# A change to a kernel

A Trainium2 kernel in Tile. Each change is traced through the code before it is run; then its result is given, and at the end why.

## The inputs

From the reference program:

~~~python
D_MODEL = 1024
BATCH = 1
SEQ = 512
DEPTH = 1
HEAD_DIM = 64
D_MIX = D_MODEL
RG_WIDTH = 3 * D_MIX // 8
HG_WIDTH = 3 * D_MIX // 8
SC_WIDTH = D_MIX - RG_WIDTH - HG_WIDTH
RG_HEADS = RG_WIDTH // HEAD_DIM
HG_HEADS = HG_WIDTH // HEAD_DIM
RG_CONV = 4
SC_CONV = 3
FFN_CONV = 3
RG_C = 8.0
HG_CHUNK = 64
D_FF = 2816
PLE_DIM = 256
EPS = 1e-6
PROJ_SIZES = [RG_WIDTH, RG_WIDTH,
              HG_WIDTH, HG_WIDTH, HG_WIDTH, HG_WIDTH,
              SC_WIDTH, SC_WIDTH, SC_WIDTH]
N_PROJ = sum(PROJ_SIZES)
PROJ_SPLITS = [int(s) for s in np.cumsum(PROJ_SIZES)[:-1]]
CHUNK = 64
Q_BLOCK = 128
NORM_EPS = 1e-6
MLA_HEADS = 8
MLA_Q_RANK = 384
MLA_KV_RANK = 256
MLA_NOPE = 64
MLA_ROPE = 32
MLA_QK_DIM = MLA_NOPE + MLA_ROPE
MLA_V = 64
ROPE_THETA = 10000.0
FOX_HEADS = 8
FOX_HEAD_DIM = 64
FOX_WIDTH = FOX_HEADS * FOX_HEAD_DIM
SSM_HEADS = 16
SSM_HEAD_DIM = 64
SSM_INNER = SSM_HEADS * SSM_HEAD_DIM
SSM_GROUPS = 2
SSM_STATE = 128
SSM_CONV = 4
N_BRANCH = 3
def setup_inputs(seed=0):
    out = dict(first_inputs(seed))
    for name, value in second_inputs(seed + 1).items():
        if name != "x":
            out[name + "_2"] = value
    return out
def setup_inputs(seed=0):
    import zlib
    import numpy as np
    out = dict(_drawn_inputs(seed))
    spreads = {}
    factors = {'rg_b_r': 8.0,
     'rg_b_i': 8.0,
     'mix_out_gain': 3.052,
     'norm_ffn_gain': 3.954,
     'norm_mix_g_2': 3.354,
     'b_gate_2': 8.0,
     'mla_q_norm_g_2': 8.0,
     'mla_kv_norm_g_2': 8.0,
     'mla_q_gain_2': 8.0,
     'mla_k_gain_2': 8.0,
     'fox_q_gain_2': 8.0,
     'fox_k_gain_2': 8.0,
     'ssm_conv_b_2': 22.966,
     'ssm_D_2': 200.0,
     'ssm_norm_g_2': 18.958,
     'norm_ffn_g_2': 12.221,
     'ffn_conv_b_2': 23.913}
    for name, (base, spread) in spreads.items():
        noise = np.random.default_rng([zlib.crc32(name.encode()), seed]).standard_normal(out[name].shape)
        drawn = base * np.exp(spread * noise) if base else spread * noise
        out[name] = __import__('jax').numpy.asarray(drawn.astype(out[name].dtype))
    for name, factor in factors.items():
        out[name] = (out[name] * factor).astype(out[name].dtype)
    return out
~~~

## The kernel

This version passes the check below. Parts that the changes do not touch are left out, as marked.

~~~python
from contextlib import ExitStack
import numpy as np
import concourse.bass as bass
import concourse.tile as tile
from concourse import mybir
F32 = mybir.dt.float32
F32R = mybir.dt.float32r
BF16 = mybir.dt.bfloat16
I32 = mybir.dt.int32
U32 = mybir.dt.uint32
AF = mybir.ActivationFunctionType
ALU = mybir.AluOpType
AX = mybir.AxisListType
PSUM = bass.MemoryType.PSUM
P = 128
T = 512
D = 1024
KD = D // P
NF = 22
EPS = 1e-6
def _fm(w, cols):
    k = w.shape[0] // P
    return np.stack([np.ascontiguousarray(w[:, c].reshape(k, P, len(c)).transpose(1, 0, 2)).reshape(P, -1) for c in cols])
def _tiles(lo, n):
    return [np.arange(lo + P * i, lo + P * (i + 1)) for i in range(n)]
def _col(v):
    return np.ascontiguousarray(v.reshape(-1, P).T)
class Cols:
    def __init__(self):
        self.parts, self.at, self.n = [], {}, 0
    def add(self, name, a):
        a = np.asarray(a)
        if a.shape[0] < P:
            a = np.concatenate([a, np.zeros((P - a.shape[0],) + a.shape[1:], a.dtype)])
        self.at[name] = (self.n, a.shape[1])
        self.parts.append(a)
        self.n += a.shape[1]
    def array(self):
        return np.ascontiguousarray(np.concatenate(self.parts, axis=1))
# ... lines 40 to 48 left out
        seg = np.arange(64 // m)
# ... lines 50 to 84 left out
    a["wz"] = _fm(w, _tiles(1152, 3) + _tiles(768, 3) + _tiles(0, 3) + _tiles(384, 3) + _tiles(1920, 3)
                  + _tiles(2304, 2) + _tiles(2560, 2) + _tiles(2816, 2))
# ... lines 87 to 93 left out
    a["wo1"] = _fm(g["w_out"][0], _tiles(0, 8))
# ... lines 95 to 138 left out
class Net:
    def __init__(self, ctx, tc, io, cat, pat, out, dumps=None):
        self.ctx, self.tc, self.nc, self.io, self.cat, self.pat, self.out = ctx, tc, tc.nc, io, cat, pat, out
        self.dumps = dumps if dumps is not None else {}
        self.n = 0
        nc = self.nc
        self.const = ctx.enter_context(tc.tile_pool(name="const", bufs=1))
        self.wp = ctx.enter_context(tc.tile_pool(name="w", bufs=2))
        self.sm = ctx.enter_context(tc.tile_pool(name="sm", bufs=8))
        self.xg = ctx.enter_context(tc.tile_pool(name="xg", bufs=8))
        self.dram = ctx.enter_context(tc.tile_pool(name="dram", bufs=1, space=bass.MemoryType.DRAM))
        self.cst = self.const.tile([P, io["consts"].shape[1]], F32, name="cst")
        self.pv = self.const.tile([P, io["pv"].shape[1]], F32, name="pv")
    def nm(self, s):
        self.n += 1
        return f"{s}_{self.n}"
    def pool(self, es, name, side=None, space=None):
        kw = {"space": space} if space else {}
        cm = self.tc.tile_pool(name=name, bufs=1, reuse_waits="tile", **kw)
        if side is None:
            return es.enter_context(cm)
        with self.tc.using_default_side(side):
            return es.enter_context(cm)
    def k(self, name, j=None, n=1):
        o, w = self.cat[name]
        return self.cst[:, o:o + w] if j is None else self.cst[:, o + j:o + j + n]
    def p(self, name, j=None, n=1):
        o, w = self.pat[name]
        return self.pv[:, o:o + w] if j is None else self.pv[:, o + j:o + j + n]
    def dump(self, name, ap):
        if name in self.dumps:
            self.nc.sync.dma_start(self.dumps[name], ap)
    def psums(self, es, **bufs):
        self.ps = self.pool(es, self.nm("ps"), space=PSUM)
        self.banks = bufs
    def psum(self, tag, shape=None):
        return self.ps.tile(shape or [P, T], F32, tag=tag, bufs=self.banks[tag], name=self.nm(tag))
    def small(self, n, tag, keep=False, dt=F32):
        if keep:
            return self.const.tile([P, n], dt, name=self.nm(tag))
        c, b = next((c, b) for c, b in ((32, 16), (96, 8), (256, 3)) if n <= c)
        return self.sm.tile([P, c], dt, tag=f"s{c}", name=self.nm(tag), bufs=b)[:, :n]
    def t(self, pool, tag, bufs, dt=F32, shape=None):
        return pool.tile(shape or [P, T], dt, tag=tag, name=self.nm(tag), bufs=bufs)
    def weights(self, src, n):
        nc = self.nc
        raw = self.wp.tile([P, 1024], F32, tag="raw", name=self.nm("raw"), bufs=3)
        hi = self.wp.tile([P, 1024], F32R, tag="whi", name=self.nm("whi"))
        lo = self.wp.tile([P, 1024], F32R, tag="wlo", name=self.nm("wlo"))
        nc.sync.dma_start(raw[:, :n], src)
        nc.scalar.copy(hi[:, :n], raw[:, :n])
        nc.vector.tensor_tensor(lo[:, :n], raw[:, :n], hi[:, :n].bitcast(F32), ALU.subtract)
        return hi, lo
    def mm3(self, out, lhs, rhs, start, stop):
        m = self.nc.tensor.matmul
        m(out, lhs[0], rhs[0], start=start, stop=False)
        m(out, lhs[0], rhs[1], start=False, stop=False)
        m(out, lhs[1], rhs[0], start=False, stop=stop)
    def proj(self, wsrc, xs):
        n = len(xs)
        hi, lo = self.weights(wsrc, n * P)
        acc = self.psum("mm")
        for k in range(n):
            s = slice(k * P, (k + 1) * P)
            self.mm3(acc, (hi[:, s], lo[:, s]), xs[k], k == 0, k == n - 1)
        return acc
    def proj_tok(self, w, kc, width, xs):
        m = self.nc.tensor.matmul
        accs = [self.psum(t) for t in ("mm", "mm", "mm", "sc")]
        n = len(xs)
        for k0 in range(0, n, kc):
            k1 = min(n, k0 + kc)
            hi, lo = self.weights(w[:, k0 * width:k1 * width], (k1 - k0) * width)
            for c in range(4):
                t = slice(c * P, (c + 1) * P)
                o = accs[c][:, :width]
                for k in range(k0, k1):
                    s = slice((k - k0) * width, (k - k0 + 1) * width)
                    xh, xl = xs[k]
                    m(o, xh[:, t], hi[:, s], start=(k == 0), stop=False)
                    m(o, xl[:, t], hi[:, s], start=False, stop=False)
                    m(o, xh[:, t], lo[:, s], start=False, stop=(k == n - 1))
        return accs
    def split(self, pool, src, gain, tag, bufs):
        nc = self.nc
        hi = self.t(pool, tag + "h", bufs, F32R)
        lo = self.t(pool, tag + "l", bufs, F32R)
        if gain is None:
            nc.scalar.copy(hi, src)
            nc.vector.tensor_tensor(lo, src, hi.bitcast(F32), ALU.subtract)
        else:
            nc.scalar.activation(hi, src, AF.Copy, scale=gain)
            nc.vector.scalar_tensor_tensor(lo, src, gain, hi.bitcast(F32), ALU.mult, ALU.subtract)
        return hi, lo
    def rsqrt(self, v, w, keep=False):
        nc = self.nc
# ... lines 235 to 245 left out
        return r
    def mean_rs(self, ps, w, n, keep=False):
        v = self.small(w, "nv")
        self.nc.vector.tensor_scalar(v, ps, 1.0 / n, EPS, ALU.mult, ALU.add)
        return self.rsqrt(v, w, keep)
    def colsum(self, ssqs, w=1, rhs=None):
        rhs = self.k("ones", 0) if rhs is None else rhs
        ps = self.psum("st")
        for c in range(4):
            for i, s in enumerate(ssqs):
                self.nc.tensor.matmul(ps[:, c * w:(c + 1) * w], s[:, c * P:(c + 1) * P], rhs,
                                      start=(i == 0), stop=(i == len(ssqs) - 1))
        return ps[:, :4 * w]
    def row(self, rs, pool, tag, bufs):
        ps = self.psum("st")
        for c in range(4):
            self.nc.tensor.matmul(ps[:, c * P:(c + 1) * P], rs[:, c:c + 1].to_broadcast([P, P]), self.k("ident"),
                                  start=True, stop=True)
        r = self.t(pool, tag, bufs)
        self.nc.scalar.copy(r, ps)
        return r
    def sumsq(self, pool, tag, bufs, xs, gains=None):
        nc = self.nc
        accs = []
        for k, x in enumerate(xs):
            s = self.t(pool, tag, bufs)
            nc.scalar.activation(s, x, AF.Square, scale=1.0 if gains is None else gains[k])
            if k < 2:
                accs.append(s)
            else:
                eng = nc.gpsimd if k % 2 == 0 else nc.vector
                eng.tensor_tensor(accs[k % 2], accs[k % 2], s, ALU.add)
        return accs
    def scaled(self, pool, acc, row, tag, bufs):
        t = self.t(pool, tag, bufs)
        self.nc.vector.tensor_tensor(t, acc, row, ALU.mult)
        return t
    def conv(self, pool, z, taps, bias, tag, bufs):
        nc = self.nc
        c = self.t(pool, tag, bufs)
        if bias is None:
            nc.scalar.activation(c, z, AF.Copy, scale=taps[-1])
        else:
            nc.scalar.activation(c, z, AF.Identity, scale=taps[-1], bias=bias)
        for d in range(1, len(taps)):
            nc.vector.scalar_tensor_tensor(c[:, d:], z[:, :T - d], taps[-1 - d], c[:, d:], ALU.mult, ALU.add)
        return c
    def head_rs(self, pool, tag, bufs, y):
        nc = self.nc
        sq = self.t(pool, tag, bufs)
        nc.scalar.activation(sq, y, AF.Square)
        rs = self.mean_rs(self.colsum([sq], 2, self.k("sel2")), 8, 64)
        rep = self.t(pool, tag, bufs, shape=[P, 8, 64])
        nc.gpsimd.tensor_copy(rep, rs.unsqueeze(2).to_broadcast([P, 8, 64]))
        ps = self.psum("st")
        for c in range(4):
            nc.tensor.matmul(ps[:, c * P:(c + 1) * P], rep[:, 2 * c:2 * c + 2, :].rearrange("p h d -> p (h d)"),
                             self.k("ident"), start=True, stop=True)
        return ps
    def log1p_exp(self, x, w, o):
        nc = self.nc
        e = self.small(w, "sp_e")
        nc.scalar.activation(e, x, AF.Abs)
        nc.scalar.activation(e, e, AF.Exp, scale=-1.0)
        q = self.small(w, "sp_q")
        nc.vector.tensor_scalar(q, e, 2.0, None, ALU.add)
        nc.vector.reciprocal(q, q)
        nc.vector.tensor_tensor(q, e, q, ALU.mult)
        nc.vector.tensor_tensor(e, q, q, ALU.mult)
        s = self.small(w, "sp_s")
        nc.vector.tensor_scalar(s, e, 1.0 / 17, 1.0 / 15, ALU.mult, ALU.add)
        for n in (13, 11, 9, 7, 5, 3, 1):
            nc.vector.tensor_tensor(s, s, e, ALU.mult)
            nc.vector.tensor_scalar(s, s, 1.0 / n, None, ALU.add)
        nc.vector.tensor_tensor(s, s, q, ALU.mult)
        nc.vector.tensor_scalar(q, x, -1.0, 0.0, ALU.mult, ALU.max)
        nc.vector.scalar_tensor_tensor(o, s, 2.0, q, ALU.mult, ALU.add)
    def residual(self, w, ys):
        for f in range(KD):
            acc = self.proj(w[f], ys)
            self.nc.vector.tensor_tensor(self.x[f], self.x[f], acc, ALU.add)
    def run(self):
        nc, io = self.nc, self.io
        xres = ExitStack()
        with ExitStack() as es:
            self.psums(es, mm=3, sc=2, st=2, ov=1)
            self.mixers1(es, xres)
        self.x4 = [self.dram.tile([P, T], F32, name=f"x4_{k}") for k in range(KD)]
        with ExitStack() as es:
            self.psums(es, mm=6, st=2)
            tp = self.pool(es, "f1")
            self.ffn(tp, self.xg, io["wu1"], io["wd1"], "g_ffn", "f1_cw", None)
            self.ple(tp)
            self.bridge(tp)
        xres.close()
        xres = ExitStack()
        with ExitStack() as es:
            self.psums(es, mm=3, sc=2, st=2, ov=1)
            self.mixers2(es, xres)
        with ExitStack() as es:
            self.psums(es, mm=6, st=2)
            tp = self.pool(es, "f2")
            self.ffn(tp, tp, io["wu2"], io["wd2"], "g_ffn2", "f2_cw", "f2_cb", out=True)
        xres.close()
    def load_x(self, es, src):
        xp = self.pool(es, self.nm("xres"), "right")
        self.x = []
        for k in range(KD):
            x = self.t(xp, "x", KD)
            self.nc.sync.dma_start(x, src[k])
            self.x.append(x)
    MB = 13
    def mixers1(self, es, xres):
        nc, io = self.nc, self.io
        yp = self.pool(es, "y1")
        inner = ExitStack()
        tp = self.pool(inner, "m1")
        t_ = lambda: self.t(tp, "t", self.MB)
        h_ = lambda: self.t(tp, "h", 12)
        x0 = []
        for k in range(KD):
            x = self.t(yp, "yh", 8)
            nc.sync.dma_start(x, io["xT"][k])
            x0.append(x)
            if k == 0:
                nc.scalar.dma_start(self.pv, io["pv"])
                nc.scalar.dma_start(self.cst, io["consts"])
        xs = [self.split(self.xg, x0[k], self.p("g_mix", k), "xg", 8) for k in range(KD)]
        rs = self.mean_rs(self.colsum(self.sumsq(tp, "t", self.MB, x0)), 4, D, True)
        row = self.row(rs, tp, "row", 1)
        lbr = self.p("hg_lb")
        e = self.small(3, "lb_e")
        nc.vector.tensor_tensor(e, lbr, lbr, ALU.subtract)
        nc.scalar.activation(e, e, AF.Exp)
        d = self.small(3, "lb_d")
        nc.vector.reciprocal(d, e)
        nc.vector.tensor_tensor(e, e, d, ALU.mult)
# ... lines 383 to 386 left out
        qd = tp.tile([P, 2, T], F32, name="qd")
        qh = [tp.tile([P, 4, 2, 64], F32, name=f"qh{i}") for i in range(3)]
        q128 = tp.tile([P, 2, 2, P], F32, name="q128")
        q256 = tp.tile([P, 2, 256], F32, name="q256")
        for b in [qd] + qh + [q128, q256]:
            nc.gpsimd.memset(b, 0.0)
        f, kk, q = [], [], []
        for j in range(3):
            z = self.scaled(tp, self.proj(io["wz"][j], xs), row, "t", self.MB)
            s = h_()
            nc.scalar.activation(s, z, AF.Sigmoid)
            nc.vector.tensor_scalar(s, s, lb1[:, j:j + 1], lb[:, j:j + 1], ALU.mult, ALU.add)
            f.append(s)
            kt = h_()
            nc.vector.tensor_scalar(kt, s, -1.0, 1.0, ALU.mult, ALU.add)
            kk.append(kt)
        for j in range(3):
            z = self.scaled(tp, self.proj(io["wz"][3 + j], xs), row, "t", self.MB)
            s = h_()
            nc.scalar.activation(s, z, AF.Sigmoid)
            nc.gpsimd.tensor_tensor(s, s, z, ALU.mult)
            q.append(s)
        vt = tp.tile([P, 4, 384], F32, name="vt")
        accs = self.proj_tok(io["wv"], 2, 384, xs)
        for c in range(4):
            nc.scalar.activation(vt[:, c], accs[c][:, :384], AF.Copy, scale=rs[:, c:c + 1])
        o = [self.hgrn_tile(tp, h_, j, f[j], kk[j], q[j], vt, qd, qh, q128, q256) for j in range(3)]
        sp = self.small(3, "sp")
        self.log1p_exp(self.p("rg_lam"), 3, sp)
        cs = self.small(9, "cs", True)
        for i, m in enumerate((-8.0, -16.0, 8.0)):
            nc.vector.tensor_scalar(cs[:, 3 * i:3 * i + 3], sp, m, None, ALU.mult)
        wrg = [tp.tile([P, 768], F32R, name=f"wrg{i}") for i in range(2)]
        raw = self.wp.tile([P, 1024], F32, tag="raw", name="wrgr", bufs=3)[:, :768]
        nc.sync.dma_start(raw, io["wrg"])
        nc.scalar.copy(wrg[0], raw)
        nc.vector.tensor_tensor(wrg[1], raw, wrg[0].bitcast(F32), ALU.subtract)
        us, hs, y = [], [], [None] * 8
        for j in range(3):
            z = self.scaled(tp, self.proj(io["wz"][6 + j], xs), row, "t", self.MB)
            us.append(self.conv(tp, z, [self.p("rg_cw", 3 * i + j) for i in range(4)], self.p("rg_cb", j), "t", self.MB))
        for j in range(3):
            u = us[j]
            uh, ul = self.split(tp, u, None, "u", 1)
            s = slice(j * P, (j + 1) * P)
            s2 = slice(384 + j * P, 384 + (j + 1) * P)
            pr = self.psum("mm")
            self.mm3(pr, (wrg[0][:, s], wrg[1][:, s]), (uh, ul), True, True)
            r = t_()
            nc.scalar.activation(r, pr, AF.Sigmoid, bias=self.p("rg_br", j))
            pi = self.psum("mm")
            self.mm3(pi, (wrg[0][:, s2], wrg[1][:, s2]), (uh, ul), True, True)
            ig = t_()
            nc.scalar.activation(ig, pi, AF.Sigmoid, bias=self.p("rg_bi", j))
            nc.gpsimd.tensor_tensor(ig, ig, u, ALU.mult)
            th = t_()
            nc.scalar.activation(th, r, AF.Tanh, scale=cs[:, 6 + j:7 + j])
            a = t_()
            nc.scalar.activation(a, r, AF.Exp, scale=cs[:, j:j + 1])
            nc.scalar.activation(r, r, AF.Exp, scale=cs[:, 3 + j:4 + j])
            nc.vector.scalar_tensor_tensor(th, r, 1.0, th, ALU.add, ALU.mult)
            nc.scalar.activation(th, th, AF.Sqrt)
            nc.gpsimd.tensor_tensor(ig, ig, th, ALU.mult)
            h = t_()
            nc.vector.tensor_tensor_scan(h, a, ig, 0.0, ALU.mult, ALU.add)
            hs.append(h)
        for j in range(3):
            z = self.scaled(tp, self.proj(io["wz"][9 + j], xs), row, "t", self.MB)
            nc.scalar.activation(z, z, AF.Gelu_apprx_tanh)
            nc.gpsimd.tensor_tensor(hs[j], hs[j], z, ALU.mult)
            ps = self.head_rs(tp, "t", self.MB, hs[j])
            nc.vector.scalar_tensor_tensor(hs[j], hs[j], self.p("g_y", j), ps, ALU.mult, ALU.mult)
            y[j] = self.split(yp, hs[j], None, "y", 8)
        for j in range(3):
            z = self.scaled(tp, self.proj(io["wz"][12 + j], xs), row, "t", self.MB)
            s = t_()
            nc.scalar.activation(s, z, AF.Sigmoid)
            nc.gpsimd.tensor_tensor(s, s, z, ALU.mult)
            ps = self.head_rs(tp, "t", self.MB, o[j])
            nc.vector.scalar_tensor_tensor(o[j], o[j], self.p("g_y", 3 + j), ps, ALU.mult, ALU.mult)
            nc.gpsimd.tensor_tensor(o[j], o[j], s, ALU.mult)
            y[3 + j] = self.split(yp, o[j], None, "y", 8)
        for j in range(2):
            zb, zc, zv = (self.scaled(tp, self.proj(io["wz"][15 + 2 * i + j], xs), row, "t", self.MB) for i in range(3))
            nc.gpsimd.tensor_tensor(zc, zc, zv, ALU.mult)
            cv = self.conv(tp, zc, [self.p("sc_cw", 2 * i + j) for i in range(3)], None, "t", self.MB)
            nc.vector.tensor_tensor(cv, cv, zb, ALU.mult)
            ps = self.head_rs(tp, "t", self.MB, cv)
            nc.vector.scalar_tensor_tensor(cv, cv, self.p("g_y", 6 + j), ps, ALU.mult, ALU.mult)
            y[6 + j] = self.split(yp, cv, None, "y", 8)
        inner.close()
        self.load_x(xres, io["xT"])
        self.residual(io["wo1"], y)
    def hgrn_tile(self, tp, h_, j, f, k, q, vt, qd, qh, q128, q256):
        nc = self.nc
        mm = nc.tensor.matmul
        H = (slice(0, 64), slice(64, 128))
        st = self.t(tp, "st", 2, shape=[P, 4, 2, P])
        for h in range(2):
            nc.scalar.copy(qd[H[h], h, :], q[H[h], :])
        for b2 in range(2):
            ps = self.psum("sc", [P, 4, P])
            for b in (2 * b2, 2 * b2 + 1):
                mm(ps[:, 2 * (b % 2):2 * (b % 2) + 2, :], k[:, b * P:(b + 1) * P], qd[:, :, b * P:(b + 1) * P], start=True, stop=True)
            nc.vector.tensor_tensor(st[:, 2 * b2:2 * b2 + 2].rearrange("p b h t -> p (b h) t"), ps,
                                    self.k("ident").unsqueeze(1).to_broadcast([P, 4, P]), ALU.mult)
        nc.vector.tensor_tensor(q, q, f, ALU.mult)
        tot, m = f, 1
        while True:
            seg = T // (2 * m)
            qv = q.rearrange("p (s two i) -> p s two i", two=2, i=m)
            kv = k.rearrange("p (s two i) -> p s two i", two=2, i=m)
            if m <= 64:
                buf = qh[(m.bit_length() - 1 + 7 * j) % 3]
                bs = 64 // m
                for h in range(2):
                    nc.scalar.copy(buf[H[h], :, h, :].rearrange("p b (s i) -> p b s i", i=m),
                                   qv[H[h], :, 1, :].rearrange("p (b s) i -> p b s i", s=bs))
                ps = self.psum("sc", [P, 4, 2, 64])
                for b in range(4):
                    mm(ps[:, b], k[:, b * P:(b + 1) * P], buf[:, b], start=True, stop=True)
                mask = self.k(f"hm{m}").bitcast(U32)
                nc.vector.copy_predicated(
                    st.rearrange("p b h (s two i) -> p (b h) s two i", two=2, i=m)[:, :, :, 1, :],
                    mask.unsqueeze(1).unsqueeze(3).to_broadcast([P, 8, bs, m]),
                    ps.rearrange("p b h (s i) -> p (b h) s i", i=m))
            elif m == 128:
                for h in range(2):
                    nc.scalar.copy(q128[H[h], :, h, :], qv[H[h], :, 1, :])
                ps = self.psum("sc", [P, 2, 2, P])
                for b in range(2):
                    mm(ps[:, b], k[:, 2 * b * P:(2 * b + 1) * P], q128[:, b], start=True, stop=True)
                s128 = self.t(tp, "s2", 3, shape=[P, 2, 2, P])
                nc.scalar.copy(s128, ps)
            else:
                for h in range(2):
                    nc.scalar.copy(q256[H[h], h, :], q[H[h], 256:])
                s256 = []
                for b in range(2):
                    ps = self.psum("sc", [P, 2, 256])
                    mm(ps, k[:, b * P:(b + 1) * P], q256, start=True, stop=True)
                    s = self.t(tp, "s2", 3, shape=[P, 2, 256])
                    nc.scalar.copy(s, ps)
                    s256.append(s)
                break
            tv = tot.rearrange("p (s two) -> p s two", two=2)
            nc.vector.tensor_tensor(qv[:, :, 1, :], qv[:, :, 1, :], tv[:, :, 0:1].to_broadcast([P, seg, m]), ALU.mult)
            nc.vector.tensor_tensor(kv[:, :, 0, :], kv[:, :, 0, :], tv[:, :, 1:2].to_broadcast([P, seg, m]), ALU.mult)
            nt = self.small(seg, "tot")
            nc.vector.tensor_tensor(nt, tv[:, :, 0], tv[:, :, 1], ALU.mult)
            tot = nt
            m *= 2
        op = self.psum("ov")
        for h in range(2):
            v = [vt[:, c, (2 * j + h) * 64:(2 * j + h + 1) * 64] for c in range(4)]
            o = op[H[h], :]
            mm(o[:, 256:], v[0], s256[0][:, h, :], start=True, stop=False)
            mm(o[:, 256:], v[1], s256[1][:, h, :], start=False, stop=False)
            mm(o[:, 256:384], v[2], st[:, 2, h, :], start=False, stop=False)
            mm(o[:, 384:], v[2], s128[:, 1, h, :], start=False, stop=False)
            mm(o[:, 384:], v[3], st[:, 3, h, :], start=False, stop=True)
            mm(o[:, 128:256], v[0], s128[:, 0, h, :], start=True, stop=False)
            mm(o[:, 128:256], v[1], st[:, 1, h, :], start=False, stop=True)
            mm(o[:, :128], v[0], st[:, 0, h, :], start=True, stop=True)
        os = h_()
        nc.scalar.activation(os, op, AF.Copy, scale=0.125)
        return os
    def ffn(self, tp, xpool, wu, wd, gain, cw, cb, out=False):
        nc = self.nc
        xs = [self.split(xpool, self.x[k], self.p(gain, k), "xg", 8) for k in range(KD)]
        rs = self.mean_rs(self.colsum(self.sumsq(tp, "sq", 3, self.x)), 4, D, True)
        row = self.row(rs, tp, "row", 1)
        j = 0
        for g in (6, 6, 5, 5):
            acts = []
            for _ in range(g):
                cs = []
                for half in range(2):
                    z = self.scaled(tp, self.proj(wu[2 * j + half], xs), row, "z", 3)
                    i = 22 * half + j
                    cs.append(self.conv(tp, z, [self.p(cw, 44 * n + i) for n in range(3)],
                                        None if cb is None else self.p(cb, i), f"c{half}", 2))
                nc.scalar.activation(cs[0], cs[0], AF.Silu)
                nc.vector.tensor_tensor(cs[0], cs[0], cs[1], ALU.mult)
                acts.append(self.split(tp, cs[0], None, "a", 12))
                j += 1
            for f in range(KD):
                acc = self.proj(wd[f][:, (j - g) * P:j * P], acts)
                nc.vector.tensor_tensor(self.x[f], self.x[f], acc, ALU.add)
                if out and j == NF:
                    nc.sync.dma_start(self.out[f], self.x[f])
    def ple(self, tp):
        nc, io = self.nc, self.io
        xs = [self.split(tp, self.x[k], None, "a", 12) for k in range(KD)]
        pt = []
        for k in range(2):
            r = self.t(tp, "sq", 3)
            nc.sync.dma_start(r, io["pT"][k])
            pt.append(self.split(tp, r, None, "p", 2))
        for f in range(KD):
            acc = self.proj(io["wpg"][f], xs)
            s = self.t(tp, "z", 3)
            nc.scalar.activation(s, acc, AF.Sigmoid)
            acc = self.proj(io["wpp"][f], pt)
            nc.vector.tensor_tensor(s, s, acc, ALU.mult)
            nc.vector.tensor_tensor(self.x[f], self.x[f], s, ALU.add)
    def bridge(self, tp):
        nc = self.nc
        gg = self.small(KD, "gg", True)
        nc.vector.tensor_tensor(gg, self.p("g_fin"), self.p("g_mix2"), ALU.mult)
        self.xs = [self.split(self.xg, self.x[k], gg[:, k:k + 1], "xg", 8) for k in range(KD)]
        s1 = self.sumsq(tp, "sq", 3, self.x)
        s2 = self.sumsq(tp, "z", 3, self.x, [self.p("g_fin", k) for k in range(KD)])
        rs = self.mean_rs(self.colsum(s1), 4, D)
        v = self.small(4, "nv")
        nc.vector.scalar_tensor_tensor(v, self.colsum(s2), 1.0 / D, rs, ALU.mult, ALU.mult)
        nc.vector.tensor_tensor(v, v, rs, ALU.mult)
        nc.vector.tensor_scalar(v, v, EPS, None, ALU.add)
        self.ru = self.small(4, "ru", True)
        nc.vector.tensor_tensor(self.ru, rs, self.rsqrt(v, 4), ALU.mult)
        self.rurow = self.row(self.ru, self.const, "rurow", 1)
        r1 = self.row(rs, tp, "row", 1)
        for k in range(KD):
            nc.vector.scalar_tensor_tensor(self.x[k], self.x[k], self.p("g_fin", k), r1, ALU.mult, ALU.mult)
            nc.sync.dma_start(self.x4[k], self.x[k])
            self.dump(f"x{k}", self.x[k])
    ZB = 6
    def mixers2(self, es, xres):
        nc, io, xs, ru, row = self.nc, self.io, self.xs, self.ru, self.rurow
        B = self.ZB
        tp = self.pool(es, "m2")
        z_ = lambda: self.t(tp, "z", B)
        o = self.pat["rows"][0]
        R = lambda a, b: self.pv[:, o + a:o + b]
        gqr, gkr, bf, dtb, al, dd = R(0, 32), R(32, 64), R(64, 72), R(72, 88), R(88, 104), R(104, 120)
        raw = self.wp.tile([P, 1024], F32, tag="raw", name="masks", bufs=3)[:, :512]
        nc.sync.dma_start(raw, io["masks"])
        b = self.small(T, "masks", True, BF16)
        nc.vector.tensor_copy(b, raw)
        bfm = {n: b[:, P * i:P * (i + 1)] for i, n in enumerate(("causal", "late", "early", "ident"))}
        mg = [self.t(tp, "mg", 8) for _ in range(KD)]
        U = lambda: self.t(tp, "u", 2, shape=[P, 4, 1024])
        inner = ExitStack()
        ap = self.pool(inner, "att")
        lat, lrs = [], []
        for g, n, off in (("g_cq", 3, 0), ("g_ckv", 2, 3)):
            zs = [self.scaled(tp, self.proj(io["wc"][off + j], xs), row, "z", B) for j in range(n)]
            lat.append([self.split(tp, z, self.p(g, j), "y", 8) for j, z in enumerate(zs)])
            lrs.append(self.mean_rs(self.colsum(self.sumsq(tp, "z", B, zs)), 4, P * n, True))
        mu = []
        for u in range(2):
            m = U()
            accs = self.proj_tok(io["wuq"][u], 2, 384, lat[0])
            for c in range(4):
                nc.scalar.activation(m[:, c, :384], accs[c][:, :384], AF.Copy, scale=lrs[0][:, c:c + 1])
            accs = self.proj_tok(io["wukv"][u], 2, 512, lat[1])
            for c in range(4):
                nc.scalar.activation(m[:, c, 384:768].rearrange("p (h d) -> p h d", d=96)[:, :, :64],
                                     accs[c][:, :256].rearrange("p (h d) -> p h d", d=64), AF.Copy, scale=lrs[1][:, c:c + 1])
                nc.scalar.activation(m[:, c, 768:], accs[c][:, 256:], AF.Copy, scale=lrs[1][:, c:c + 1])
            mu.append(m)
# ... lines 648 to 651 left out
        def fox_proj(u):
            m = U()
            for half in range(2):
                accs = self.proj_tok(io[f"wf{u}"][half], 2, 384, xs)
                for c in range(4):
                    nc.scalar.activation(m[:, c, half * 384:half * 384 + 384], accs[c][:, :384], AF.Copy, scale=ru[:, c:c + 1])
            fu[u] = m
# ... lines 659 to 703 left out
                            nc.tensor.transpose(ps[:96, c * P:(c + 1) * P], src[:, c, 2 * hp + h], self.k("ident"))
# ... lines 705 to 724 left out
                        nc.tensor.transpose(ps[:, c * P:(c + 1) * P], m[:, c, 256 * i + hp * P:256 * i + (hp + 1) * P], self.k("ident"))
# ... lines 726 to 734 left out
        def gates(b, f, dst):
            g = self.scaled(tp, self.proj(io["wg"][8 * b + f], xs), row, "z", B)
            nc.scalar.activation(g if dst is None else dst, g, AF.Sigmoid, bias=self.p("b_gate", 8 * b + f))
            return g
        def branch(b, w, ys):
            for f in range(KD):
                g = gates(b, f, None)
                acc = self.proj(w[f], ys)
                nc.vector.tensor_tensor(g, g, acc, ALU.mult)
                nc.gpsimd.tensor_tensor(mg[f], mg[f], g, ALU.add)
# ... lines 745 to 750 left out
        ps = self.psum("st")
# ... lines 752 to 774 left out
    TB = 6
    PB = 3
    def rotate(self, x1, x2, cos, sin, n):
        nc = self.nc
        sh = [P, 4, n, 16]
        cb, sb = (a.unsqueeze(2).to_broadcast(sh) for a in (cos, sin))
        ta, tb = (self.small(n * 64, "ro").rearrange("p (c h i) -> p c h i", c=4, i=16) for _ in range(2))
        nc.vector.tensor_tensor(ta, x2, sb, ALU.mult)
        nc.vector.tensor_tensor(tb, x1, sb, ALU.mult)
        nc.vector.tensor_tensor(x1, x1, cb, ALU.mult)
        nc.vector.tensor_tensor(x2, x2, cb, ALU.mult)
        nc.vector.tensor_tensor(x1, x1, ta, ALU.subtract)
        nc.vector.tensor_tensor(x2, x2, tb, ALU.add)
    def rotary(self, tp):
# ... lines 789 to 810 left out
        pi = 3.1415925
# ... lines 812 to 816 left out
        return (a.rearrange("p (c i) -> p c i", i=16) for a in (cosT, sinT))
    def attend(self, ap, heads, kd, m, voff, mask, ys, tp):
        nc = self.nc
        ov = self.psum("ov")
# ... lines 821 to 838 left out
                    nc.tensor.transpose(pt[:, b * P:(b + 1) * P], p[:, b * P:(b + 1) * P], self.k("ident"))
# ... lines 840 to 848 left out
    def ssm(self, tp, U, spl, al, dd, between):
        nc, io, xs, ru, row = self.nc, self.io, self.xs, self.ru, self.rurow
        B = self.ZB
        mm = nc.tensor.matmul
# ... lines 853 to 855 left out
        A = self.small(16, "A")
# ... lines 857 to 860 left out
        ps = self.psum("st")
# ... lines 862 to 867 left out
        ps = self.psum("st")
# ... lines 869 to 874 left out
        ps = self.psum("st")
# ... lines 876 to 879 left out
        ard = self.dram.tile([16, T], F32, name="ard")
        nc.sync.dma_start(ard, ar)
        def chan(i, pool, tag, bufs):
            z = self.scaled(tp, self.proj(io["wx"][i], xs), row, "z", B)
            j = (i + 8) % 12
            cv = self.conv(tp, z, [self.p("s_cw", 12 * n + j) for n in range(4)], self.p("s_cb", j), "z", B)
            u = cv if pool is None else self.t(pool, tag, bufs)
            nc.scalar.activation(u, cv, AF.Silu)
            return u
        BC = [chan(i, tp, "bc", 4) for i in range(4)]
        btok = sp.tile([P, 4, 2, P], F32, name="btok")
# ... lines 891 to 894 left out
                nc.tensor.transpose(ps[:, c, :], BC[g][:, c * P:(c + 1) * P], self.k("ident"))
# ... lines 896 to 908 left out
                nc.tensor.transpose(ps[:, c, :], u[:, c * P:(c + 1) * P], self.k("ident"))
            nc.scalar.copy(xt[:, :, i * P:(i + 1) * P], ps)
        S = U()
# ... lines 912 to 972 left out
                nc.tensor.transpose(ps[:, c, :], xt[:, c, i * P:(i + 1) * P], self.k("ident"))
            yc.append(self.split(tp, ps.rearrange("p c t -> p (c t)"), self.p("g_ssm", i), "y", 8))
        return yc
def build(nc, arrays, cat, pat, out, dumps=None, **kw):
    io = {}
    for k, v in arrays.items():
        io[k] = nc.dram_tensor(f"in_{k}", v.shape, mybir.dt.from_np(v.dtype), kind="ExternalInput").ap()
    with tile.TileContext(nc, **kw) as tc:
        with ExitStack() as ctx:
            Net(ctx, tc, io, cat, pat, out, dumps).run()
    return {f"in_{k}": v for k, v in arrays.items()}
def kernel(**inputs):
    import concourse.bacc as bacc
    from concourse.bass_utils import run_bass_kernel_spmd
    arrays, cat, pat = layout(inputs)
    nc = bacc.Bacc("TRN2", target_bir_lowering=False, num_devices=1)
    out = nc.dram_tensor("out", [KD, P, T], F32, kind="ExternalOutput").ap()
    r = run_bass_kernel_spmd(nc, [build(nc, arrays, cat, pat, out)], core_ids=[0])
    return np.ascontiguousarray(r.results[0]["out"].reshape(D, T).T)[None]
~~~

## The check

Each version is built for the chip and then run in the instruction-level simulator with its race detector on. The run must end, and the outputs must be finite and agree with the reference within bounds. A version can fail by a data race, a semaphore race, a deadlock, NaN or inf, wrong values, a read of memory that it has not written, or a refusal by the build. The simulator fills memory that was never written with NaN and refuses most reads of bytes that still belong to an earlier tile. Tile gives a tile its slot at its first write; tiles of one tag take their slots in the order in which the code first writes them, while other ready work may be reordered; a deadlock over slots is found when the kernel is built.

## Change 1, to the kernel above

~~~diff
--- before.py
+++ after.py
@@ -194,13 +194,13 @@
         m(out, lhs[0], rhs[0], start=start, stop=False)
         m(out, lhs[0], rhs[1], start=False, stop=False)
         m(out, lhs[1], rhs[0], start=False, stop=stop)
-    def proj(self, wsrc, xs):
+    def proj(self, wsrc, xs, w=None, order=None):
         n = len(xs)
-        hi, lo = self.weights(wsrc, n * P)
+        hi, lo = w or self.weights(wsrc, n * P)
         acc = self.psum("mm")
-        for k in range(n):
+        for i, k in enumerate(order or range(n)):
             s = slice(k * P, (k + 1) * P)
-            self.mm3(acc, (hi[:, s], lo[:, s]), xs[k], k == 0, k == n - 1)
+            self.mm3(acc, (hi[:, s], lo[:, s]), xs[k], i == 0, i == n - 1)
         return acc
     def proj_tok(self, w, kc, width, xs):
         m = self.nc.tensor.matmul
@@ -290,18 +290,6 @@
         for d in range(1, len(taps)):
             nc.vector.scalar_tensor_tensor(c[:, d:], z[:, :T - d], taps[-1 - d], c[:, d:], ALU.mult, ALU.add)
         return c
-    def head_rs(self, pool, tag, bufs, y):
-        nc = self.nc
-        sq = self.t(pool, tag, bufs)
-        nc.scalar.activation(sq, y, AF.Square)
-        rs = self.mean_rs(self.colsum([sq], 2, self.k("sel2")), 8, 64)
-        rep = self.t(pool, tag, bufs, shape=[P, 8, 64])
-        nc.gpsimd.tensor_copy(rep, rs.unsqueeze(2).to_broadcast([P, 8, 64]))
-        ps = self.psum("st")
-        for c in range(4):
-            nc.tensor.matmul(ps[:, c * P:(c + 1) * P], rep[:, 2 * c:2 * c + 2, :].rearrange("p h d -> p (h d)"),
-                             self.k("ident"), start=True, stop=True)
-        return ps
     def log1p_exp(self, x, w, o):
         nc = self.nc
         e = self.small(w, "sp_e")
@@ -320,9 +308,9 @@
         nc.vector.tensor_tensor(s, s, q, ALU.mult)
         nc.vector.tensor_scalar(q, x, -1.0, 0.0, ALU.mult, ALU.max)
         nc.vector.scalar_tensor_tensor(o, s, 2.0, q, ALU.mult, ALU.add)
-    def residual(self, w, ys):
+    def residual(self, w, ys, order=None):
         for f in range(KD):
-            acc = self.proj(w[f], ys)
+            acc = self.proj(w[f], ys, order=order)
             self.nc.vector.tensor_tensor(self.x[f], self.x[f], acc, ALU.add)
     def run(self):
         nc, io = self.nc, self.io
@@ -361,18 +349,22 @@
         inner = ExitStack()
         tp = self.pool(inner, "m1")
         t_ = lambda: self.t(tp, "t", self.MB)
-        h_ = lambda: self.t(tp, "h", 12)
+        h_ = lambda: self.t(tp, "h", 9)
+        w0 = None
         x0 = []
         for k in range(KD):
             x = self.t(yp, "yh", 8)
-            nc.sync.dma_start(x, io["xT"][k])
+            (nc.sync if k % 2 == 0 else nc.scalar).dma_start(x, io["xT"][k])
             x0.append(x)
             if k == 0:
                 nc.scalar.dma_start(self.pv, io["pv"])
-                nc.scalar.dma_start(self.cst, io["consts"])
+                w0 = self.weights(io["wz"][0], KD * P)
+        nc.scalar.dma_start(self.cst, io["consts"])
         xs = [self.split(self.xg, x0[k], self.p("g_mix", k), "xg", 8) for k in range(KD)]
+        zf = [self.proj(io["wz"][j], xs, w0 if j == 0 else None) for j in range(2)]
         rs = self.mean_rs(self.colsum(self.sumsq(tp, "t", self.MB, x0)), 4, D, True)
         row = self.row(rs, tp, "row", 1)
+        zf.append(self.proj(io["wz"][2], xs))
         lbr = self.p("hg_lb")
         e = self.small(3, "lb_e")
         nc.vector.tensor_tensor(e, lbr, lbr, ALU.subtract)
@@ -392,7 +384,7 @@
             nc.gpsimd.memset(b, 0.0)
         f, kk, q = [], [], []
         for j in range(3):
-            z = self.scaled(tp, self.proj(io["wz"][j], xs), row, "t", self.MB)
+            z = self.scaled(tp, zf[j], row, "t", self.MB)
             s = h_()
             nc.scalar.activation(s, z, AF.Sigmoid)
             nc.vector.tensor_scalar(s, s, lb1[:, j:j + 1], lb[:, j:j + 1], ALU.mult, ALU.add)
@@ -410,7 +402,29 @@
         accs = self.proj_tok(io["wv"], 2, 384, xs)
         for c in range(4):
             nc.scalar.activation(vt[:, c], accs[c][:, :384], AF.Copy, scale=rs[:, c:c + 1])
-        o = [self.hgrn_tile(tp, h_, j, f[j], kk[j], q[j], vt, qd, qh, q128, q256) for j in range(3)]
+        o = [None] * 3
+        gens = [self.hgrn_tile(tp, h_, j, f[j], kk[j], q[j], vt, qd, qh, q128, q256, o) for j in range(3)]
+        while gens:
+            gens = [g for g in gens if next(g, True) is None]
+        y = [None] * 8
+        def sums(tiles):
+            ps = self.psum("st")
+            for i, t in enumerate(tiles):
+                sq = t_()
+                nc.scalar.activation(sq, t, AF.Square)
+                for c in range(4):
+                    nc.tensor.matmul(ps[:, 8 * i + 2 * c:8 * i + 2 * c + 2], sq[:, c * P:(c + 1) * P], self.k("sel2"), start=True, stop=True)
+            return self.mean_rs(ps[:, :8 * len(tiles)], 8 * len(tiles), 64)
+        def spread(rs, i):
+            rep = self.t(tp, "t", self.MB, shape=[P, 8, 64])
+            nc.vector.tensor_copy(rep, rs[:, 8 * i:8 * i + 8].unsqueeze(2).to_broadcast([P, 8, 64]))
+            ps = self.psum("st")
+            for c in range(4):
+                nc.tensor.matmul(ps[:, c * P:(c + 1) * P], rep[:, 2 * c:2 * c + 2, :].rearrange("p h d -> p (h d)"),
+                                 self.k("ident"), start=True, stop=True)
+            return ps
+        def normed(t, j, rs, i):
+            nc.vector.scalar_tensor_tensor(t, t, self.p("g_y", j), spread(rs, i), ALU.mult, ALU.mult)
         sp = self.small(3, "sp")
         self.log1p_exp(self.p("rg_lam"), 3, sp)
         cs = self.small(9, "cs", True)
@@ -421,67 +435,73 @@
         nc.sync.dma_start(raw, io["wrg"])
         nc.scalar.copy(wrg[0], raw)
         nc.vector.tensor_tensor(wrg[1], raw, wrg[0].bitcast(F32), ALU.subtract)
-        us, hs, y = [], [], [None] * 8
+        us, hs = [], []
         for j in range(3):
             z = self.scaled(tp, self.proj(io["wz"][6 + j], xs), row, "t", self.MB)
             us.append(self.conv(tp, z, [self.p("rg_cw", 3 * i + j) for i in range(4)], self.p("rg_cb", j), "t", self.MB))
+        rr, ii = [], []
         for j in range(3):
             u = us[j]
-            uh, ul = self.split(tp, u, None, "u", 1)
-            s = slice(j * P, (j + 1) * P)
-            s2 = slice(384 + j * P, 384 + (j + 1) * P)
-            pr = self.psum("mm")
-            self.mm3(pr, (wrg[0][:, s], wrg[1][:, s]), (uh, ul), True, True)
-            r = t_()
-            nc.scalar.activation(r, pr, AF.Sigmoid, bias=self.p("rg_br", j))
-            pi = self.psum("mm")
-            self.mm3(pi, (wrg[0][:, s2], wrg[1][:, s2]), (uh, ul), True, True)
-            ig = t_()
-            nc.scalar.activation(ig, pi, AF.Sigmoid, bias=self.p("rg_bi", j))
-            nc.gpsimd.tensor_tensor(ig, ig, u, ALU.mult)
-            th = t_()
+            uu = self.split(tp, u, None, "u", 1)
+            for k, lst, b in ((0, rr, "rg_br"), (1, ii, "rg_bi")):
+                s = slice(384 * k + j * P, 384 * k + (j + 1) * P)
+                acc = self.psum("mm")
+                self.mm3(acc, (wrg[0][:, s], wrg[1][:, s]), uu, True, True)
+                r = t_()
+                nc.scalar.activation(r, acc, AF.Sigmoid, bias=self.p(b, j))
+                lst.append(r)
+            nc.gpsimd.tensor_tensor(u, ii[j], u, ALU.mult)
+        for j in range(3):
+            r, th, a = rr[j], t_(), ii[j]
             nc.scalar.activation(th, r, AF.Tanh, scale=cs[:, 6 + j:7 + j])
-            a = t_()
             nc.scalar.activation(a, r, AF.Exp, scale=cs[:, j:j + 1])
             nc.scalar.activation(r, r, AF.Exp, scale=cs[:, 3 + j:4 + j])
             nc.vector.scalar_tensor_tensor(th, r, 1.0, th, ALU.add, ALU.mult)
-            nc.scalar.activation(th, th, AF.Sqrt)
-            nc.gpsimd.tensor_tensor(ig, ig, th, ALU.mult)
-            h = t_()
-            nc.vector.tensor_tensor_scan(h, a, ig, 0.0, ALU.mult, ALU.add)
-            hs.append(h)
+            rr[j] = th
+        for j in range(3):
+            nc.scalar.activation(rr[j], rr[j], AF.Sqrt)
+            nc.gpsimd.tensor_tensor(us[j], us[j], rr[j], ALU.mult)
+            nc.vector.tensor_tensor_scan(rr[j], ii[j], us[j], 0.0, ALU.mult, ALU.add)
+            hs.append(rr[j])
+        cvs = []
+        for j in range(2):
+            zb, zc, zv = (self.scaled(tp, self.proj(io["wz"][15 + 2 * i + j], xs), row, "t", self.MB) for i in range(3))
+            nc.gpsimd.tensor_tensor(zc, zc, zv, ALU.mult)
+            cv = self.conv(tp, zc, [self.p("sc_cw", 2 * i + j) for i in range(3)], None, "t", self.MB)
+            nc.vector.tensor_tensor(cv, cv, zb, ALU.mult)
+            cvs.append(cv)
+        ro = sums(o)
+        zs = []
         for j in range(3):
             z = self.scaled(tp, self.proj(io["wz"][9 + j], xs), row, "t", self.MB)
             nc.scalar.activation(z, z, AF.Gelu_apprx_tanh)
             nc.gpsimd.tensor_tensor(hs[j], hs[j], z, ALU.mult)
-            ps = self.head_rs(tp, "t", self.MB, hs[j])
-            nc.vector.scalar_tensor_tensor(hs[j], hs[j], self.p("g_y", j), ps, ALU.mult, ALU.mult)
-            y[j] = self.split(yp, hs[j], None, "y", 8)
+        rc = sums(cvs)
         for j in range(3):
             z = self.scaled(tp, self.proj(io["wz"][12 + j], xs), row, "t", self.MB)
             s = t_()
             nc.scalar.activation(s, z, AF.Sigmoid)
             nc.gpsimd.tensor_tensor(s, s, z, ALU.mult)
-            ps = self.head_rs(tp, "t", self.MB, o[j])
-            nc.vector.scalar_tensor_tensor(o[j], o[j], self.p("g_y", 3 + j), ps, ALU.mult, ALU.mult)
-            nc.gpsimd.tensor_tensor(o[j], o[j], s, ALU.mult)
+            normed(o[j], 3 + j, ro, j)
+            zs.append(s)
+        for j in range(2):
+            normed(cvs[j], 6 + j, rc, j)
+            y[6 + j] = self.split(yp, cvs[j], None, "y", 8)
+        rh = sums(hs)
+        for j in range(3):
+            nc.vector.tensor_tensor(o[j], o[j], zs[j], ALU.mult)
             y[3 + j] = self.split(yp, o[j], None, "y", 8)
-        for j in range(2):
-            zb, zc, zv = (self.scaled(tp, self.proj(io["wz"][15 + 2 * i + j], xs), row, "t", self.MB) for i in range(3))
-            nc.gpsimd.tensor_tensor(zc, zc, zv, ALU.mult)
-            cv = self.conv(tp, zc, [self.p("sc_cw", 2 * i + j) for i in range(3)], None, "t", self.MB)
-            nc.vector.tensor_tensor(cv, cv, zb, ALU.mult)
-            ps = self.head_rs(tp, "t", self.MB, cv)
-            nc.vector.scalar_tensor_tensor(cv, cv, self.p("g_y", 6 + j), ps, ALU.mult, ALU.mult)
-            y[6 + j] = self.split(yp, cv, None, "y", 8)
+        for j in range(3):
+            normed(hs[j], j, rh, j)
+            y[j] = self.split(yp, hs[j], None, "y", 8)
         inner.close()
         self.load_x(xres, io["xT"])
-        self.residual(io["wo1"], y)
-    def hgrn_tile(self, tp, h_, j, f, k, q, vt, qd, qh, q128, q256):
+        self.residual(io["wo1"], y, (6, 7, 3, 4, 5, 0, 1, 2))
+    def hgrn_tile(self, tp, h_, j, f, k, q, vt, qd, qh, q128, q256, out):
         nc = self.nc
         mm = nc.tensor.matmul
         H = (slice(0, 64), slice(64, 128))
-        st = self.t(tp, "st", 2, shape=[P, 4, 2, P])
+        st = self.t(tp, "st", 3, shape=[P, 4, 2, P])
         for h in range(2):
             nc.scalar.copy(qd[H[h], h, :], q[H[h], :])
         for b2 in range(2):
@@ -492,17 +512,18 @@
                                     self.k("ident").unsqueeze(1).to_broadcast([P, 4, P]), ALU.mult)
         nc.vector.tensor_tensor(q, q, f, ALU.mult)
         tot, m = f, 1
+        yield
         while True:
             seg = T // (2 * m)
             qv = q.rearrange("p (s two i) -> p s two i", two=2, i=m)
             kv = k.rearrange("p (s two i) -> p s two i", two=2, i=m)
             if m <= 64:
-                buf = qh[(m.bit_length() - 1 + 7 * j) % 3]
+                buf = qh[j]
                 bs = 64 // m
                 for h in range(2):
                     nc.scalar.copy(buf[H[h], :, h, :].rearrange("p b (s i) -> p b s i", i=m),
                                    qv[H[h], :, 1, :].rearrange("p (b s) i -> p b s i", s=bs))
-                ps = self.psum("sc", [P, 4, 2, 64])
+                ps = self.psum(("sc", "st")[(j + m.bit_length()) % 2], [P, 4, 2, 64])
                 for b in range(4):
                     mm(ps[:, b], k[:, b * P:(b + 1) * P], buf[:, b], start=True, stop=True)
                 mask = self.k(f"hm{m}").bitcast(U32)
@@ -532,10 +553,11 @@
             tv = tot.rearrange("p (s two) -> p s two", two=2)
             nc.vector.tensor_tensor(qv[:, :, 1, :], qv[:, :, 1, :], tv[:, :, 0:1].to_broadcast([P, seg, m]), ALU.mult)
             nc.vector.tensor_tensor(kv[:, :, 0, :], kv[:, :, 0, :], tv[:, :, 1:2].to_broadcast([P, seg, m]), ALU.mult)
-            nt = self.small(seg, "tot")
-            nc.vector.tensor_tensor(nt, tv[:, :, 0], tv[:, :, 1], ALU.mult)
-            tot = nt
+            tot = tv[:, :, 0]
+            nc.vector.tensor_tensor(tot, tot, tv[:, :, 1], ALU.mult)
             m *= 2
+            if m < 256:
+                yield
         op = self.psum("ov")
         for h in range(2):
             v = [vt[:, c, (2 * j + h) * 64:(2 * j + h + 1) * 64] for c in range(4)]
@@ -548,9 +570,8 @@
             mm(o[:, 128:256], v[0], s128[:, 0, h, :], start=True, stop=False)
             mm(o[:, 128:256], v[1], st[:, 1, h, :], start=False, stop=True)
             mm(o[:, :128], v[0], st[:, 0, h, :], start=True, stop=True)
-        os = h_()
-        nc.scalar.activation(os, op, AF.Copy, scale=0.125)
-        return os
+        out[j] = f
+        nc.scalar.activation(out[j], op, AF.Copy, scale=0.125)
     def ffn(self, tp, xpool, wu, wd, gain, cw, cb, out=False):
         nc = self.nc
         xs = [self.split(xpool, self.x[k], self.p(gain, k), "xg", 8) for k in range(KD)]
~~~

### Trace

1. Hunks in order.
 - `proj` gains `w` and `order`, with start and stop now on position `i`.
 - `head_rs` goes.
 - `residual` passes `order`.
 - `mixers1` prologue: tag "h" goes from 12 to 9 slots, x loads alternate over two queues, `w0` is preloaded, the `cst` load moves after the loop, and three projections `zf` are issued early.
 - `zf[j]` replaces the projection in the f loop.
 - `hgrn_tile` calls become generators in round robin; helpers `sums`, `spread`, `normed` are new.
 - The gate section reuses tiles of tag "t" and is reordered.
 - In `hgrn_tile`: SBUF tag "st" goes from 2 to 3, buffer is `qh[j]`, PSUM tag alternates "sc"/"st", `tot` is updated in place inside `f`, output lands in `f`.

2. `proj`. With `order=(6,7,3,4,5,0,1,2)`, i=0 takes k=6 with start, i=7 takes k=2 with stop. The slice `s` and `xs[k]` both follow k, so weights and activations still pair, and all eight indices occur once. `w or self.weights(...)`: `w0` is a two-tuple, hence true, holding 1024 columns of `wz[0]`, the matrix that j=0 needs. Other callers keep the defaults.

3. Prologue. Is `cst` or `pv` read before it is loaded? `pv` is loaded at k=0, and its first read is `self.p("g_mix", k)` after the loop. `cst` is first read by `colsum` (`k("ones")`), after `nc.scalar.dma_start(self.cst, ...)`. Projections 0 and 1 read neither. The scalar copy of `w0` waits only on its own raw load, which has nothing behind it.

4. PSUM "mm" has three banks. `zf` opens three accumulators before any is read. Between them come `colsum` and `row`, which use "st" alone, so PE is not stuck. The first `scaled` frees bank 0, and the q projections and `proj_tok` ask for "mm" only afterwards. No cycle: a fourth accumulator waits on `scaled(tp, zf[0], row, ...)`, whose `row` needs no "mm".

5. Tag "h" with nine slots: the f loop takes s and kt three times (6), the q loop takes three more (9). `hgrn_tile` no longer calls `h_`; `out[j] = f` reuses a live tile. Count is exactly 9, so nothing waits.

6. Generator control. `next(g, True) is None` keeps a generator that yielded and drops one that ended. Yields: one before the loop, then after m=1,2,...,64 (m becomes 128, below 256). After m=128, m is 256, no yield; the same trip enters the else branch, breaks and runs the output matmuls. So `s128` and `s256` exist when used. In that last trip the three tiles run one after another, so tag "s2" (3 slots: one s128, two s256) is freed by j's output matmuls before j+1 writes. In that trip all matmuls of j precede those of j+1 in code.

7. In-place `tot`. At m=1, `tv` views `f` as [P,256,2]; q and k are scaled from it, then even elements become the pair products. At m=2, `tot` is 256 elements with stride 2, split again to [P,128,2]: element 0 is f0·f1, element 1 is f2·f3. At m=128, four values, `tv` [P,2,2], seg 2. Values equal the former separate `nt`. Does anybody still need the original `f`? `kt` was computed from s earlier, and `q*f` stands before the loop. The final `out[j]` write follows all reads of `f` through tile dependencies. The output's elements coincide with in0 exactly, and in1 is disjoint from it.

8. `qh[j]` for every m. Each m writes all 64 columns of the four blocks, on partition half h and head index h; the opposite halves stay at the memset zero. Rewriting for the next m is ordered after the matmuls by Tile. `qd` is shared by three tiles, but its writes wait for the previous tile's matmuls; `q128` and `q256` likewise.

9. PSUM tag alternation. m=1 gives j=0 "st", j=1 "sc", j=2 "st"; m=64 (bit length 7) the same. Shape [P,4,2,64] is 512 fp32, one bank. Each is consumed by one `copy_predicated` and freed, with no later tile of the tag needed first. Each matmul is a closed start/stop group, so the Trainium skill's rule that a start clears bits and not data for the bank does no harm. SBUF "st" has three tiles live at once and three slots. Space: +4 KiB for "st", −6 KiB for "h", so the pool shrinks.

10. Tag "t", 13 slots. us: 3 live. The r/ig loop adds 6, so 9. The `th` loop adds 3 while each r dies: at most 12. Then `a = ii[j]` overwrites a gate already consumed by `nc.gpsimd.tensor_tensor(u, ii[j], u, ...)`. After the scan hs holds 3. The conv section peaks at 3+1+3=7; afterwards 5. The gate loop has 5 plus zs up to 3, z and `rep`: 10. No shortage. Math: u·ig·sqrt goes to the scan with a, as before; the scan overwrites `rr[j]` after gpsimd read it.

11. `sums`. Writes columns 8i+2c to 8i+2c+2: for three tiles, 0..23, all read columns written; two tiles, 0..15. `mean_rs` with width 24 falls in the 32 class. `ro` holds one of 16 "s32" slots across `rc`; `rsqrt` is partly left out, but a handful of temporaries fits. `spread` slices 8 per tile in the same (c, head) layout that `rep[:, 2c:2c+2]` expects. `normed` reads one PSUM tensor on Vector, which the Trainium skill allows. Normalisation of o still precedes the silu gate, and hs is summed after the gelu product.

12. "yh": x0's eight slots free after split and sumsq, long before y is written; the y order 6,7,3,4,5,0,1,2 fills all eight. Does a removed `head_rs` have another caller? None in the printed lines; parts of `ssm`, `mla`, `fox` are left out.

13. Weighing: no fault stands. The riskiest new access is the in-place strided product in `f`, closed by `nc.vector.tensor_tensor(q, q, f, ALU.mult)` preceding it and by `kt` having its own tile. Next is the exact-fit slot count of "h" and "st", which closes at 9 and 3. The forecast is a pass.

Verdict before the run: it passes the check (chance of passing: 89 in 100).

### Result

The version passed the check.

## Why change 1 passed

A near version deadlocked:

~~~text
DeadlockException: Deadlock detected!
Tile tot_120_643 (needed by I-644, InstTensorTensor from kernel.py::557) is waiting for a slot of tag 's256' of pool 'sm' (bufs=3); all of that tag's slots are held by tot_114_607, tot_116_619, tot_118_631.
Tile mm_242_1304 (needed by I-1305, InstMatmult from kernel.py::194) is waiting for a slot of tag 'mm' of pool 'ps_1' (bufs=3); all of that tag's slots are held by mm_226_1199, mm_231_1232, mm_236_1265.
Tile whi_250_1365 (needed by I-1368, InstTensorCopy from kernel.py::189) is waiting for a slot of tag 'whi' of pool 'w' (bufs=2); all of that tag's slots are held by whi_240_1299, whi_245_1332.
[cut]
~~~

From that version to this one:

~~~diff
--- before.py
+++ after.py
@@ -554,9 +554,9 @@
             nc.vector.tensor_tensor(qv[:, :, 1, :], qv[:, :, 1, :], tv[:, :, 0:1].to_broadcast([P, seg, m]), ALU.mult)
             nc.vector.tensor_tensor(kv[:, :, 0, :], kv[:, :, 0, :], tv[:, :, 1:2].to_broadcast([P, seg, m]), ALU.mult)
-            nt = self.small(seg, "tot")
-            nc.vector.tensor_tensor(nt, tv[:, :, 0], tv[:, :, 1], ALU.mult)
-            tot = nt
+            tot = tv[:, :, 0]
+            nc.vector.tensor_tensor(tot, tot, tv[:, :, 1], ALU.mult)
             m *= 2
-            yield
+            if m < 256:
+                yield
         op = self.psum("ov")
         for h in range(2):
~~~

The easiest place to break was slots, once `while gens:` runs three `hgrn_tile` generators in step. `small` puts widths 97 to 256 in class s256 with three slots; `nt` had width 256 at m=1 and 128 at m=2.

The first round stops at the yield before the loop; after the second round all three slots hold the m=1 products, the message's tot_114, tot_116 and tot_118. The m=2 product tot_120 needs a fourth, while the holder it reads, likely tot_114, cannot be released before that very multiply. The "mm" and "whi" lines are likely later waiters.

`tot = tv[:, :, 0]` with the in-place multiply takes no slot: the product goes into `f`, already used by `nc.vector.tensor_tensor(q, q, f, ALU.mult)`. The former kernel ran one tile to its end, so it needed two s256 slots at a time.

`if m < 256:` closes a second trap. With a yield after m=128, three `s128` tiles would fill tag "s2" (three slots) before any `s256`, and their readers come only in the final matmuls. The printed message does not show that one, and no run of it alone is shown.

The rule, from the message and the code: a slot frees only after its tile's last access, so live tiles of a tag must not exceed its slots.

On a chip. No chip run of this version is shown, and a pass in the simulator leaves that open.

The trace in hindsight. The forecast was right. Step 6 decided half of it: no yield after m=128, so "s2" serves one tile's `s128` and two `s256` at a time. Step 7 proved the values of the in-place `tot` but never counted s256 slots, the reason the near version fails; step 13 therefore names a value hazard as the riskiest access. Step 11 guessed that `rsqrt` needs "a handful of temporaries"; its lines are left out, and the pass settles that doubt for this build. The exact fits of nine "h" and three "st" slots also held.

To carry over. When sequential calls become interleaved generators, count for every shared tag the tiles all generators hold at each yield, plus the next one each must write before its old one is released.
